# A change to a kernel

A Trainium2 kernel in raw Bass. Each change is traced through the code before it is run; then its result is given, and at the end why.

## The inputs

From the reference program:

~~~python
D_MODEL = 1024
BATCH = 1
SEQ = 2048
DEPTH = 1
DEC_BATCH = 1
DEC_SEQ = 64
PAST_LEN = 128
CHUNK = 64
EPS = 1e-6
NEG_INF = -1e30
MLA_HEADS = 8
MLA_NOPE = 64
MLA_ROPE = 32
MLA_V = 64
Q_LORA = 256
KV_LORA = 128
ROPE_BASE = 10000.0
MLA_SCALE = 1.0 / math.sqrt(MLA_NOPE + MLA_ROPE)
Q_BLOCK = 128
SWA_HEADS = 8
SWA_KV_HEADS = 2
SWA_GROUP = SWA_HEADS // SWA_KV_HEADS
SWA_HEAD_DIM = 64
WINDOW = 128
WIN_CHUNKS = WINDOW // CHUNK
SWA_SCALE = 1.0 / math.sqrt(SWA_HEAD_DIM)
N_BUCKETS = 32
MAX_DISTANCE = 128
D_FF = 2816
CONV_W = 3
MLA_WIDTH = MLA_HEADS * MLA_V
SWA_WIDTH = SWA_HEADS * SWA_HEAD_DIM
SWA_KV_WIDTH = SWA_KV_HEADS * SWA_HEAD_DIM
D_MIX = MLA_WIDTH + SWA_WIDTH
D_IN = Q_LORA + KV_LORA + MLA_ROPE + SWA_WIDTH + 2 * SWA_KV_WIDTH
IN_SPLIT_POINTS = (Q_LORA, Q_LORA + KV_LORA, Q_LORA + KV_LORA + MLA_ROPE,
                   Q_LORA + KV_LORA + MLA_ROPE + SWA_WIDTH,
                   Q_LORA + KV_LORA + MLA_ROPE + SWA_WIDTH + SWA_KV_WIDTH)
def setup_inputs(seed: int = 0) -> dict:
    key = jax.random.key(seed)
    ks = jax.random.split(key, 32)
    f32 = jnp.float32
    def nrm(k, shape, scale):
        return jax.random.normal(k, shape, f32) * scale
    def gain(k, n):
        return 1.0 + 0.05 * jax.random.normal(k, (DEPTH, n), f32)
    return {
        "x_prompt": nrm(ks[0], (BATCH, SEQ, D_MODEL), 1.0),
        "x_sample": nrm(ks[1], (DEC_BATCH, DEC_SEQ, D_MODEL), 1.0),
        "cache_mla_ckv": nrm(ks[2], (DEPTH, DEC_BATCH, PAST_LEN, KV_LORA), 1.0),
        "cache_mla_kpe": nrm(ks[3], (DEPTH, DEC_BATCH, PAST_LEN, MLA_ROPE), 1.0),
        "cache_swa_k": nrm(ks[4], (DEPTH, DEC_BATCH, WINDOW, SWA_KV_HEADS, SWA_HEAD_DIM), 1.0),
        "cache_swa_v": nrm(ks[5], (DEPTH, DEC_BATCH, WINDOW, SWA_KV_HEADS, SWA_HEAD_DIM), 1.0),
        "state_ffn_conv": nrm(ks[6], (DEPTH, DEC_BATCH, CONV_W - 1, 2 * D_FF), 1.0),
        "rel_bias": nrm(ks[7], (N_BUCKETS, SWA_HEADS), 0.2),
        "g_attn_pre": gain(ks[8], D_MODEL),
        "g_attn_post": gain(ks[9], D_MODEL),
        "g_ffn_pre": gain(ks[10], D_MODEL),
        "g_ffn_post": gain(ks[11], D_MODEL),
        "w_in": nrm(ks[12], (DEPTH, D_MODEL, D_IN), D_MODEL ** -0.5),
        "g_q": gain(ks[13], Q_LORA),
        "w_uq": nrm(ks[14], (DEPTH, Q_LORA, MLA_HEADS * (MLA_NOPE + MLA_ROPE)), Q_LORA ** -0.5),
        "g_kv": gain(ks[15], KV_LORA),
        "w_ukv": nrm(ks[16], (DEPTH, KV_LORA, MLA_HEADS * (MLA_NOPE + MLA_V)), KV_LORA ** -0.5),
        "swa_sinks": nrm(ks[17], (DEPTH, SWA_HEADS), 0.5),
        "w_out": nrm(ks[18], (DEPTH, D_MIX, D_MODEL), D_MIX ** -0.5),
        "w_up": nrm(ks[19], (DEPTH, D_MODEL, 2 * D_FF), D_MODEL ** -0.5),
        "conv_w": nrm(ks[20], (DEPTH, CONV_W, 2 * D_FF), CONV_W ** -0.5),
        "conv_b": nrm(ks[21], (DEPTH, 2 * D_FF), 0.01),
        "w_down": nrm(ks[22], (DEPTH, D_FF, D_MODEL), D_FF ** -0.5),
    }
def setup_inputs(seed=0):
    import zlib
    import numpy as np
    out = dict(_drawn_inputs(seed))
    spreads = {}
    factors = {'swa_sinks': 8.0, 'conv_b': 6.622}
    for name, (base, spread) in spreads.items():
        noise = np.random.default_rng([zlib.crc32(name.encode()), seed]).standard_normal(out[name].shape)
        drawn = base * np.exp(spread * noise) if base else spread * noise
        out[name] = __import__('jax').numpy.asarray(drawn.astype(out[name].dtype))
    for name, factor in factors.items():
        out[name] = (out[name] * factor).astype(out[name].dtype)
    return out
~~~

## The kernel

This version passes the check below. Parts that the changes do not touch are left out, as marked.

~~~python
from contextlib import ExitStack
import concourse.bass as bass
from concourse import mybir
ALU = mybir.AluOpType
ACT = mybir.ActivationFunctionType
F32 = mybir.dt.float32
F32R = mybir.dt.float32r
AX_X = mybir.AxisListType.X
P = 128
D_MODEL = 1024
SEQ = 2048
DEC = 64
PAST = 128
# ... lines 14 to 17 left out
NOPE = 64
ROPE = 32
V_DIM = 64
# ... lines 21 to 23 left out
MLA_SCALE = 1.0 / (NOPE + ROPE) ** 0.5
# ... lines 25 to 33 left out
KD = D_MODEL // P
KF = D_FF // P
BLOCKS = 5
TB = 424
TL = TOK - (BLOCKS - 1) * TB
TLP = TL - DEC
HALF = KF // 2
IN_TILES = 10
N_REL = WINDOW + 2 * CHUNK - 1
def project_inputs(nc, d):
    with ExitStack() as ctx:
        def sb(name, shape, dt=F32):
            return ctx.enter_context(nc.sbuf_tensor(name, shape, dt))
        def sem(name):
            return ctx.enter_context(nc.semaphore(name))
        SLOTS = 4
        RAWS = 2
        RING = 4
        NX = 24
        w_raw = sb("pi_w_raw", [P, RAWS, KD, P])
        w_hi = sb("pi_w_hi", [P, SLOTS, KD, P], F32R)
        w_lo = sb("pi_w_lo", [P, SLOTS, KD, P], F32R)
        x_raw = sb("pi_x_raw", [P, KD, TB])
        x_hi = sb("pi_x_hi", [P, 2, KD, TB], F32R)
        x_lo = sb("pi_x_lo", [P, 2, KD, TB], F32R)
        sq = sb("pi_sq", [P, 2, TB])
        zeros = sb("pi_zeros", [P, WINDOW])
        ones = sb("pi_ones", [P, P])
        ss = sb("pi_ss", [P, TB])
        rms = sb("pi_rms", [P, 2, TB])
# ... lines 64 to 70 left out
        gx = sb("pi_gx", [P, KD])
        eps_col = sb("pi_eps", [P, 1])
# ... lines 73 to 77 left out
        old_raw = sb("pi_old_raw", [P, PAST])
        old_hi = sb("pi_old_hi", [P, PAST], F32R)
        old_lo = sb("pi_old_lo", [P, PAST], F32R)
        turn = sb("pi_turn", [P, 2, TB])
        turned = sb("pi_turned", [P, 2, TB])
        ring = sb("pi_ring", [P, RING, 2, 512], F32R)
        acc = ctx.enter_context(nc.psum_tensor("pi_acc", [P, 2, 512], F32))
        st = ctx.enter_context(nc.psum_tensor("pi_st", [P, 2, 512], F32))
# ... lines 86 to 93 stand in the diff
        wx_hi_made = sem("pi_wx_hi_made")
        wx_split = sem("pi_wx_split")
        w_hi_made = sem("pi_w_hi_made")
        w_split = sem("pi_w_split")
        chunk_done = sem("pi_chunk_done")
        acc_free = sem("pi_acc_free")
        x_hi_made = sem("pi_x_hi_made")
        x_split = sem("pi_x_split")
        sq_made = sem("pi_sq_made")
        sq_added = sem("pi_sq_added")
        summed = [sem("pi_summed0"), sem("pi_summed1"), sem("pi_summed2")]
        rms_made = [sem("pi_rms0"), sem("pi_rms1"), sem("pi_rms2")]
# ... lines 106 to 125 left out
        block = ctx.enter_context(nc.Block())
        TILES = IN_TILES * BLOCKS
        def cols(b):
            return TB * b, TB if b < BLOCKS - 1 else TL
        PER = [("nope", i) for i in range(4)] + [("rope", g) for g in range(2)] + \
# ... lines 131 to 137 stand in the diff
            if b > 0:
                for e in after[j]:
                    one(b - 1, e)
        def last_expansions(one):
            for e in range(len(PER)):
                one(BLOCKS - 1, e)
            for e in range(len(OLD)):
                one(BLOCKS, e)
        def item(b, e):
            return PER[e] if b < BLOCKS else OLD[e]
# ... lines 148 to 151 left out
            return 10 * b + e + 1
        def width(b, e):
            kind, _ = item(b, e)
            if kind in ("value", "old value"):
                return (cols(b)[1] // 4 if kind == "value" else PAST), 512
# ... lines 157 to 169 stand in the diff
                if b >= 2:
                    sp.wait_ge(ex_free, bank(b - 2, 6))
                for g in range(4):
                    sp.dma_start(rope[32 * g:32 * g + 32, b % 2, :, 0:n],
                                 d["rope_rows"][:, :, col:col + n]).then_inc(rope_in[b % 2], 16)
            def head_cols(lo, hi):
                return d["w_head"][:, :, lo:hi].rearrange("h p c -> p h c")
            for t in range(RAWS, SLOTS + 1):
                load_w(t)
            sp.wait_ge(made, 2)
            sp.dma_start(d["k_scr"][:, 0:WINDOW], zeros[:, 0:WINDOW]).then_inc(tail_out, 16)
            load_rope(0)
            sp.dma_start(old_raw[:], d["cache_ckv"]).then_inc(old_in, 16)
            def wx(lo, hi):
# ... lines 184 to 196 stand in the diff
                kind, i = item(b, e)
                _, slot, _ = place(b, e)
                rows, n = width(b, e)
                if kind == "rope":
# ... lines 201 to 203 left out
                c0 = cols(b)[0] if b < BLOCKS else TOK
# ... lines 205 to 215 left out
            for b in range(BLOCKS):
                col, n = cols(b)
                last = b == BLOCKS - 1
                for j in range(IN_TILES):
                    g = j % 2
                    t = IN_TILES * b + j
# ... lines 222 to 237 stand in the diff
                        sp.wait_ge(staged, 6 * b + j - 3)
                    if 4 <= j < 8:
                        sp.dma_start(d["q_scr"][j - 4][:, col:col + n], stage[:, g, 0:n]).then_inc(stored[g], 16)
                    if j == 8:
# ... lines 242 to 244 left out
                    if last and j >= 8:
# ... lines 246 to 249 left out
                    if j == 5 and b >= 1 and not last:
                        load_rope(b + 1)
            last_expansions(keep)
            sp.wait_ge(kpe_stored, 16 * BLOCKS)
            sp.wait_ge(ckv_stored, 16 * BLOCKS)
            for g in range(2):
                sp.wait_ge(stored[g], 16 * 3 * BLOCKS)
            total = len(PER) * BLOCKS + len(OLD)
            for s in range(RING):
                sp.wait_ge(ring_out[s], 16 * len(range(s, total, RING)))
# ... lines 260 to 271 stand in the diff
                    act.wait_ge(rstd_made[1], b + 1)
                act.activation(rms[:, min(kind, 1), 0:n], st[:, min(kind, 1), 0:n], ACT.Sqrt, bias=eps_col[:, 0:1],
# ... lines 274 to 283 stand in the diff
                _, slot, uses = place(b, e)
                rows, n = width(b, e)
                if kind in ("value", "old value"):
                    return
                if uses:
                    act.wait_ge(ring_out[slot], 16 * uses)
                if kind == "rope":
                    act.wait_ge(turn_done, 2 * b + i + 1)
                    src = turned[:, i, 0:n]
                else:
# ... lines 294 to 311 stand in the diff
                for j in range(IN_TILES):
                    t = IN_TILES * b + j
                    if t + SLOTS - 1 < TILES and t > 0:
                        w_hi_of(t + SLOTS - 1)
                    if j == 0 and b > 0:
                        root(0, b, n, D_MODEL)
                    if 1 <= j <= KD and not last:
                        x_tile(b + 1, j - 1, 1 - par)
                    if j == 2:
# ... lines 321 to 333 stand in the diff
                            act.wait_ge(lat_done, 3 * b + m + 1)
                            act.activation(lat_hi[:, m, 0:n], lat[:, m, 0:n], ACT.Copy).then_inc(lat_hi_made, 1)
                    expansions(b, j, split_high)
            last_expansions(split_high)
        @block.gpsimd
        def _(pool):
# ... lines 340 to 360 stand in the diff
                dve.wait_ge(x_hi_made, 8 * b + k + 1)
                dve.scalar_tensor_tensor(out=x_lo[:, par, k], in0=x_raw[:, k, 0:TB], scalar=gx[:, k:k + 1],
                                         in1=x_hi[:, par, k].bitcast(F32), op0=ALU.mult,
                                         op1=ALU.subtract).then_inc(x_split, 1)
            def invert(kind, b, n):
                dve.wait_ge(rms_made[kind], b + 1)
                dve.reciprocal(rstd[:, min(kind, 1), 0:n], rms[:, min(kind, 1), 0:n]).then_inc(rstd_made[kind], 1)
                dve.wait_ge(rstd_made[kind], b + 1)
            def rope_low(b, i):
# ... lines 370 to 372 left out
                dve.tensor_tensor(ring[:, slot, 1, 0:w], turned[:, i, 0:w], ring[:, slot, 0, 0:w].bitcast(F32),
                                  ALU.subtract).then_inc(turn_lo, 1)
            def split_low(b, e):
# ... lines 376 to 385 left out
                if kind == "rope":
# ... lines 387 to 391 left out
                    for part in range(2):
                        dve.wait_ge(ex_done, first + part + 1)
                        dve.tensor_tensor(turn[:, part, 0:n], ex[:, (first + part) % 4, 0:n],
                                          rope[:, b % 2, part, 0:n], ALU.mult).then_inc(ex_free, 1)
# ... lines 396 to 401 left out
                dve.wait_ge(ring_hi, highs(b, e))
                dve.tensor_tensor(ring[0:rows, slot, 1, 0:n], ex[0:rows, bank(b, e) % 4, 0:n],
                                  ring[0:rows, slot, 0, 0:n].bitcast(F32), ALU.subtract).then_inc(ex_free, 1)
            def split_low_in_turn(b, e):
# ... lines 406 to 424 stand in the diff
                def product_times_rstd(j, out, sem_, rows=slice(0, P)):
                    dve.wait_ge(chunk_done, IN_TILES * b + j + 1)
                    dve.tensor_tensor(out, acc[rows, j % 2, 0:n], rstd[rows, 0, 0:n], ALU.mult).then_inc(sem_, 1)
                for j in range(IN_TILES):
                    g = j % 2
                    t = IN_TILES * b + j
                    if t + SLOTS - 1 < TILES and t > 0:
                        w_lo_of(t + SLOTS - 1)
                    if j == 0 and b > 0:
                        invert(0, b, n)
                    if j < 2:
                        product_times_rstd(j, lat[:, j, 0:n], acc_free)
                    if 1 <= j <= KD and not last:
                        x_tile(b + 1, j - 1, 1 - par)
# ... lines 439 to 442 left out
                    if j == 3:
                        if b:
                            dve.wait_ge(kpe_stored, 16 * b)
                        product_times_rstd(3, kp[64:P, 0, 0:n], kp_made, slice(64, P))
# ... lines 447 to 455 left out
                                          ALU.add).then_inc(kpe_made, 1)
                    if j >= 4:
                        if 3 * b + (j - 4) // 2:
                            dve.wait_ge(stored[g], 16 * (3 * b + (j - 4) // 2))
# ... lines 460 to 476 stand in the diff
                                              ALU.subtract).then_inc(lat_split, 1)
                    expansions(b, j, split_low_in_turn)
            last_expansions(split_low_in_turn)
        @block.tensor
        def _(pe):
            pe.wait_ge(made, 3)
            def total(kind, parts, n):
                for m, part in enumerate(parts):
                    mm = pe.matmul(st[:, min(kind, 1), 0:n], ones[:], part, start=(m == 0), stop=(m == len(parts) - 1))
                mm.then_inc(summed[kind], 1)
            def three(out, lhs_hi, lhs_lo, rhs_hi, rhs_lo, first=True, last=True):
                pe.matmul(out, lhs_hi, rhs_hi, start=first, stop=False)
                pe.matmul(out, lhs_hi, rhs_lo, start=False, stop=False)
                return pe.matmul(out, lhs_lo, rhs_hi, start=False, stop=last)
            def from_queries(out, at, step, n):
                for m in range(2):
                    mm = three(out, wx_hi[:, at + step * m], wx_lo[:, at + step * m], lat_hi[:, m, 0:n],
                               lat_lo[:, m, 0:n], m == 0, m == 1)
                return mm
            def expand(b, e):
                kind, i = item(b, e)
                rows, n = width(b, e)
                if e == 0:
                    if b == 0:
                        pe.wait_ge(wx_split, 4)
                    if b < BLOCKS:
                        pe.wait_ge(lat_split, 3 * b + 3)
                at = bank(b, e)
                for part in range(2 if kind == "rope" else 1):
                    if at + part >= 4:
                        pe.wait_ge(ex_free, at + part - 3)
                    out = ex[0:rows, (at + part) % 4, 0:n]
                    if kind == "nope":
                        mm = from_queries(out, i, 4, n)
                    elif kind == "rope":
                        mm = from_queries(out, 8 + 4 * part + i, 2, n)
                    elif kind == "key":
                        mm = three(out, wx_hi[:, 16 + i], wx_lo[:, 16 + i], lat_hi[:, 2, 0:n], lat_lo[:, 2, 0:n])
                    elif kind == "old key":
                        mm = three(out, wx_hi[:, 16 + i], wx_lo[:, 16 + i], old_hi[:], old_lo[:])
                    else:
                        vw_hi = wx_hi[:, 20:24].rearrange("p a c -> p (a c)")
                        vw_lo = wx_lo[:, 20:24].rearrange("p a c -> p (a c)")
                        if kind == "value":
                            c = slice(i * rows, (i + 1) * rows)
                            mm = three(out, lat_hi[:, 2, c], lat_lo[:, 2, c], vw_hi, vw_lo)
                        else:
                            mm = three(out, old_hi[:], old_lo[:], vw_hi, vw_lo)
                    mm.then_inc(ex_done, 1)
            for b in range(BLOCKS):
                n, par = cols(b)[1], b % 2
# ... lines 528 to 554 stand in the diff
                    expansions(b, j, expand)
            last_expansions(expand)
def window_attention(nc, d, ahead):
    with ExitStack() as ctx:
        def sb(name, shape, dt=F32):
            return ctx.enter_context(nc.sbuf_tensor(name, shape, dt))
        def sem(name):
            return ctx.enter_context(nc.semaphore(name))
# ... lines 563 to 587 left out
        sc = ctx.enter_context(nc.psum_tensor("wa_sc", [P, 4, 2, W2], F32))
        tr = ctx.enter_context(nc.psum_tensor("wa_tr", [P, 2, 4, P], F32))
        ov = ctx.enter_context(nc.psum_tensor("wa_ov", [P, HEADS, SWA_DIM], F32))
        tt = ctx.enter_context(nc.psum_tensor("wa_tt", [P, 4, P], F32))
        const_in = sem("wa_const_in")
# ... lines 593 to 651 left out
        def _(sp):
            sp.dma_start(ident[:], d["identity"]).then_inc(const_in, 16)
            sp.dma_start(onehot[:], d["onehot"]).then_inc(const_in, 16)
            sp.dma_start(rel[:], d["rel_bias"]).then_inc(const_in, 16)
            sp.dma_start(sink[:], d["sinks"]).then_inc(const_in, 16)
# ... lines 657 to 687 left out
            def store(t, p, n):
                sp.wait_ge(out_copied, t + 3)
                cols = bass.ds(t * P, P) if n == P else slice(SEQ, TOK)
# ... lines 691 to 704 left out
        def _(pool):
# ... lines 706 to 709 left out
            for g in range(2):
                pool.memset(ahead["v"][:, g, :, V_DIM * (1 - g):V_DIM * (2 - g)], 1.0).then_inc(rows_set, 1)
# ... lines 712 to 716 left out
        def _(pe):
            pe.wait_ge(const_in, 64)
# ... lines 719 to 725 left out
            def front(t, p, n):
                keys = W2 if n == P else WINDOW + DEC
                pe.wait_ge(qkv_in[p], 48 * nth(t, p) if n == P else 48 * (NT // 2) + 64)
                for q in range(4):
                    pe.wait_ge(biased, 4 * t + q + 1)
                    for e in range(2):
                        h = 2 * q + e
                        rows = slice(0, 64) if h < SWA_GROUP else slice(64, P)
                        mm = pe.matmul(sc[0:n, q, e, 0:keys], q_t[rows, p, h % 4, 0:n], k_t[rows, p, 0:keys],
                                       start=True, stop=True)
                    mm.then_inc(sc_done, 1)
# ... lines 737 to 745 left out
            def back(t, p, n):
                keys = (P, P if n == P else DEC)
                for g in range(4):
                    pe.wait_ge(exp_done, 8 * t + 2 * g + 2)
                    pe.wait_ge(tr_copied, 4 * t + g + 1)
                    for m in range(4):
                        half = m % 2
                        mm = pe.transpose(tr[0:keys[half], g % 2, m, 0:n],
                                          prob[0:n, p, 2 * g + m // 2, half * P:half * P + keys[half]],
                                          ident[0:n, 0:n])
                    mm.then_inc(tr_done, 1)
# ... lines 757 to 761 left out
            def values(t, p, n, keys, g):
# ... lines 763 to 768 left out
                for m in range(4):
                    h, half = 2 * g + m // 2, m % 2
                    kv = h // SWA_GROUP * SWA_DIM
                    src = ((v[:, 1 - p], v[:, p]) if n == P else (v_cache, v_new))[half]
                    mm = pe.matmul(ov[0:n, h], probT[0:keys[half], g, m, 0:n],
                                   src[0:keys[half], kv:kv + SWA_DIM], start=(half == 0), stop=(half == 1))
                if g == 3:
                    mm.then_inc(ov_done, 1)
            def tail(t, p, n):
# ... lines 778 to 780 left out
                for m in range(4):
                    mm = pe.transpose(tt[:, m, 0:n], out[0:n, p, 2 * m:2 * m + 2].rearrange("p a b -> p (a b)"),
                                      ident[0:n, 0:n])
                mm.then_inc(out_turned, 1)
            walk(pe, front, back, tail)
        @block.scalar
        def _(act):
# ... lines 788 to 799 left out
            def keep_v(t, p, n):
                act.wait_ge(v_turned, t + 1)
                act.activation((v[:, p] if n == P else v_new)[0:n], tt[0:n, 0, :], ACT.Copy).then_inc(v_copied, 1)
            def back(t, p, n):
                for g in range(4):
                    act.wait_ge(tr_done, 4 * t + g + 1)
                    act.activation(probT[:, g], tr[:, g % 2], ACT.Copy).then_inc(tr_copied, 1)
                if n == P:
                    keep_v(t + 1, 1 - p, P if not (isinstance(t, int) and t == NT - 1) else DEC)
            def tail(t, p, n):
                act.wait_ge(out_turned, t + 1)
                act.wait_ge(att_out[p], 16 * nth(t, p))
                act.activation(outT[:, p, :, 0:n], tt[:, :, 0:n], ACT.Copy).then_inc(out_copied, 1)
            def late():
                act.wait_ge(ahead["in"], 32)
                for g in range(2):
                    act.activation(ahead["k"][64:96, g, 0], ahead["kpe"][64:96], ACT.Copy).then_inc(high_made, 1)
            walk(act, front, back, tail, back_first=True, late=late)
        @block.vector
        def _(dve):
            dve.sem_inc(biased, 4)
            dve.sem_inc(normed, 1)
            dve.wait_ge(const_in, 64)
# ... lines 823 to 860 left out
            def late():
                for g in range(2):
                    dve.wait_ge(high_made, g + 1)
                    dve.tensor_tensor(ahead["k"][64:96, g, 1], ahead["kpe"][64:96],
                                      ahead["k"][64:96, g, 0].bitcast(F32), ALU.subtract)
            walk(dve, front, back, tail, late=late)
def latent_attention(nc, d, ahead):
    with ExitStack() as ctx:
        def sb(name, shape, dt=F32):
            return ctx.enter_context(nc.sbuf_tensor(name, shape, dt))
        def sem(name):
            return ctx.enter_context(nc.semaphore(name))
        def psum(name, shape):
            return ctx.enter_context(nc.psum_tensor(name, shape, F32))
        UQ = 512
        QT = UQ // P
        KR = NOPE + ROPE + 1
# ... lines 878 to 885 left out
        part = sb("la_part", [P, 2, QT, 6])
# ... lines 887 to 924 left out
        first_tile = [tiles.index((pos, 0)) for pos in range(len(ORDER))]
        last_tile = [first_tile[pos] + len(key_tiles(u)) - 1 for pos, u in enumerate(ORDER)]
        first_chunk = [chunks.index((pos, 0)) for pos in range(len(ORDER))]
# ... lines 928 to 952 left out
        def out_rows(p):
            return slice(p * V_DIM, (p + 1) * V_DIM)
# ... lines 955 to 957 left out
        def walk(eng, prologue, step, tail):
            prologue()
            def pair(i, last):
                for p in range(2):
                    for s in range(NKT):
                        step(i, p, s, not (last and p == 1))
# ... lines 964 to 1003 left out
        def _(pool):
            for g in range(2):
                pool.memset(part[:, g], LOW).then_inc(prep, 1)
# ... lines 1007 to 1017 left out
        def _(pe):
# ... lines 1019 to 1028 left out
            def max_row(i, p, pos):
# ... lines 1030 to 1032 left out
                for t in range(QT if ORDER[pos] < 4 else 1):
                    mm = pe.transpose(mt[0:1, t * P:(t + 1) * P], top[:, (5 * p + pos) % 2, t:t + 1], ident[:])
                mm.then_inc(mt_done, 1)
            def score_tile(i, p, s):
# ... lines 1037 to 1044 left out
                for term, (a, b) in enumerate(((0, 0), (0, 1), (1, 0))):
                    mm = pe.matmul(out, k[0:KR, p, a, c0:c0 + keys], q[0:KR, p, b, n0 + off:n0 + n],
                                   start=(term == 0), stop=(term == 2))
                mm.then_inc(sc_done, 1)
            def value_tile(i, p, s):
# ... lines 1050 to 1055 left out
                if diag:
                    pe.wait_ge(masked, 2 * len(diagonal) * i + len(diagonal) * p + diagonal.index(s) + 1)
# ... lines 1058 to 1085 left out
        def _(act):
            def row(i, p, pos):
# ... lines 1088 to 1090 left out
                act.activation(q[96:97, p, 0, n0:n0 + n], mt[0:1, 0:n], ACT.Copy, scale=-1.0).then_inc(row_set, 1)
            def exp_tile(i, p, s):
# ... lines 1093 to 1098 left out
                act.activation(prob[0:keys, (NKT * p + s) % RING, off:n], sc[0:keys, s % 3, off:n], ACT.Exp,
                               scale=MLA_SCALE).then_inc(exp_done, 1)
            def keep_output(i, p, pos):
# ... lines 1102 to 1104 left out
                act.activation(raw[:, pos, 0:n], ov[:, (5 * p + pos) % 2, 0:n], ACT.Copy).then_inc(ov_kept, 1)
# ... lines 1106 to 1125 left out
        def _(dve):
            dve.wait_ge(prep, 3)
            def maximum(i, p, pos, m):
# ... lines 1129 to 1134 left out
                op = dve.tensor_reduce(part[0:rows, par, t, slot:slot + 1], sx[0:rows, bank, 0:seen], AX_X, ALU.max)
                if diag:
                    op = dve.tensor_reduce(part[64:P, par, t, 0:1], sx[64:P, bank, seen:n], AX_X, ALU.max)
                op.then_inc(sx_free, 1)
            def maxima(i, p, pos):
# ... lines 1140 to 1142 left out
                dve.tensor_reduce(top[0:rows, par, 0:count], part[0:rows, par, 0:count, 0:slots], AX_X,
                                  ALU.max).then_inc(top_done, 1)
            def invert(i, p, pos, t, n_parts):
                y, n = unit_no(i, p, pos), cols(ORDER[pos])[1]
                if t == 0:
                    ge(dve, normed, y)
                    dve.wait_ge(ov_kept, y + 1)
                span = slice(t * P, min(n, (t + 1) * P))
                op = dve.reciprocal(rec[out_rows(p), span], raw[out_rows(1 - p), pos, span])
                if t == n_parts - 1:
                    op.then_inc(rec_done, 1)
# ... lines 1154 to 1168 left out
            def step(i, p, s, more):
                for pos, m in plan(s, more):
                    maxima_after(*(following(i, p) if pos in OF_NEXT else (i, p)), pos, m)
                for i_, p_, pos, t, n in norms(i, p, s):
                    invert(i_, p_, pos, t, n)
                    if t == n - 1:
                        norm(i_, p_, pos)
            def tail():
                for t in range(4):
                    invert(LAST, 1, len(ORDER) - 1, t, 4)
                norm(LAST, 1, len(ORDER) - 1)
            walk(dve, prologue, step, tail)
def mix_and_ffn(nc, d):
    with ExitStack() as ctx:
        def sb(name, shape, dt=F32):
            return ctx.enter_context(nc.sbuf_tensor(name, shape, dt))
        def sem(name):
            return ctx.enter_context(nc.semaphore(name))
        w_raw = sb("mf_w_raw", [P, 2, HALF, P])
        w_hi = sb("mf_w_hi", [P, 2, HALF, P], F32R)
        w_lo = sb("mf_w_lo", [P, 2, HALF, P], F32R)
# ... lines 1190 to 1203 left out
        sq = sb("mf_sq", [P, 2, TB])
        ss = sb("mf_ss", [P, 2, TB])
        rms = sb("mf_rms", [P, TB])
        rstd = sb("mf_rstd", [P, 2, TB])
        zeros = sb("mf_zeros", [P, TB])
        ones = sb("mf_ones", [P, P])
# ... lines 1210 to 1212 left out
        eps_col = sb("mf_eps", [P, 1])
        acc = ctx.enter_context(nc.psum_tensor("mf_acc", [P, 2, 512], F32))
        st = ctx.enter_context(nc.psum_tensor("mf_st", [P, 512], F32))
        const_in = sem("mf_const_in")
        prep = sem("mf_prep")
        w_in = [sem("mf_w_in0"), sem("mf_w_in1")]
        att_in = sem("mf_att_in")
        att_first = [sem(f"mf_att_first{k}") for k in range(KD // 2)]
        x_in = sem("mf_x_in")
        w_hi_made = sem("mf_w_hi_made")
        w_split = sem("mf_w_split")
        chunk_done = sem("mf_chunk_done")
# ... lines 1225 to 1227 left out
        sq_made = sem("mf_sq_made")
        sq_added = sem("mf_sq_added")
        summed = sem("mf_summed")
        rms_made = sem("mf_rms_made")
# ... lines 1232 to 1271 left out
        def walk(eng, do):
# ... lines 1273 to 1326 left out
            def down_projection(B):
# ... lines 1328 to 1330 left out
                for i in range(KD // 2):
                    for e in range(4):
                        dd, half = e // 2, e % 2
# ... lines 1334 to 1384 left out
        def _(sp):
            def begin():
                sp.dma_start(w_raw[:, 0, 0:KD], d["w_out"][0]).then_inc(w_in[0], 16)
                for k in range(0, KD, 2):
                    sp.dma_start(y[:, k:k + 2, 0:TB], d["att"][:, k:k + 2, 0:TB]).then_inc(att_first[k // 2], 16)
                sp.dma_start(w_raw[:, 1, 0:KD], d["w_out"][1]).then_inc(w_in[1], 16)
                sp.dma_start(eps_col[:], d["eps"]).then_inc(const_in, 16)
                sp.dma_start(gains[:], d["gains"]).then_inc(const_in, 16)
                sp.dma_start(conv_w[:], d["conv_w"]).then_inc(const_in, 16)
                sp.dma_start(conv_b[:], d["conv_b"]).then_inc(const_in, 16)
                sp.dma_start(halo_s[:], d["conv_state"]).then_inc(const_in, 16)
                sp.dma_start(x1[:, 0:KD], d["x"][:, :, 0:TB]).then_inc(x_in, 16)
            def load_att(col, n):
                sp.dma_start(y[:, :, 0:n], d["att"][:, :, bass.ds(col, n)]).then_inc(att_in, 16)
            def look(cp, g, kind, idx):
                sp.wait_ge(w_split, cp + g + 1)
                if kind == "out":
                    sp.dma_start(w_raw[:, g, 0:KD], d["w_out"][bass.ds(2 * idx + g, 1)]
                                 .rearrange("o p k m -> p (o k) m")).then_inc(w_in[g], 16)
                elif kind == "up":
                    sp.dma_start(w_raw[:, g, 0:KD], d["w_up"][bass.ds(2 * idx + g, 1)]
                                 .rearrange("o p k m -> p (o k) m")).then_inc(w_in[g], 16)
                else:
                    sp.dma_start(w_raw[:, g], d["w_down"][2 * idx + g]).then_inc(w_in[g], 16)
# ... lines 1409 to 1411 left out
            def load_next(B, prev):
# ... lines 1413 to 1417 left out
                sp.dma_start(x1[:, bass.ds(B.next.par * KD, KD), 0:B.next.n],
                             d["x"][:, :, bass.ds(B.next.col, B.next.n)]).then_inc(x_in, 16)
            def end(B):
# ... lines 1421 to 1423 left out
                sp.wait_ge(y_made, KD * BLOCKS)
                sp.dma_start(d["y"][:, :, B.col:B.col + B.n], y[:, :, 0:B.n]).then_inc(y_out, 16)
                sp.wait_ge(y_out, 16 * BLOCKS)
# ... lines 1427 to 1429 left out
        def _(pool):
            def begin():
                pool.memset(zeros[:], 0.0).then_inc(prep, 1)
                pool.memset(ones[:], 1.0).then_inc(prep, 1)
                pool.memset(halo[:], 0.0).then_inc(prep, 1)
                pool.wait_ge(prep, 3)
                pool.sem_inc(sq_added, 2)
            def add_square(kind, slot, sqi, n, first, norm):
                if first and not (isinstance(norm, int) and norm == 0):
                    pool.wait_ge(summed, norm)
# ... lines 1440 to 1457 left out
        def _(pe):
            def begin():
                pe.wait_ge(prep, 3)
            def chunk(g, c, t, rhs_hi, rhs_lo, n, count, first, last, wait_k=None):
# ... lines 1462 to 1464 left out
                for k in range(count):
                    if wait_k:
                        wait_k(k)
                    for m, (w, x) in enumerate(((w_hi, rhs_hi), (w_hi, rhs_lo), (w_lo, rhs_hi))):
                        mm = pe.matmul(acc[:, t_bank[0], 0:n], w[:, g, k], x[:, k, 0:n],
# ... lines 1470 to 1482 left out
            def down_mm(B, i, dd, half, c, t):
# ... lines 1484 to 1486 left out
                part = slice(half * HALF, (half + 1) * HALF)
# ... lines 1488 to 1495 left out
        def _(act):
            def w_hi_of(g, load, count):
                act.wait_ge(w_in[g], 16 * load)
                act.activation(w_hi[:, g, 0:count], w_raw[:, g, 0:count], ACT.Copy).then_inc(w_hi_made, 1)
# ... lines 1500 to 1526 left out
            def invert(kind, idx, n):
                act.wait_ge(summed, idx + 1)
                act.activation(rms[:, 0:n], st[:, 0:n], ACT.Sqrt, bias=eps_col[:, 0:1],
                               scale=1.0 / D_MODEL).then_inc(rms_made, 1)
# ... lines 1531 to 1571 left out
        def _(dve):
            def w_lo_of(c, g, count):
                dve.wait_ge(w_hi_made, c + 1)
                dve.tensor_tensor(w_lo[:, g, 0:count], w_raw[:, g, 0:count], w_hi[:, g, 0:count].bitcast(F32),
                                  ALU.subtract).then_inc(w_split, 1)
# ... lines 1577 to 1590 left out
            def invert(kind, idx, n):
                dve.wait_ge(rms_made, idx + 1)
                dve.reciprocal(rstd[:, kind, 0:n], rms[:, 0:n]).then_inc(rstd_made, 1)
                dve.wait_ge(rstd_made, idx + 1)
# ... lines 1595 to 1653 left out
def load_head(sp, d, ahead, i, g):
# ... lines 1655 to 1657 left out
    half = slice(V_DIM * g, V_DIM * (g + 1))
# ... lines 1659 to 1662 left out
    for part in range(2):
# ... lines 1664 to 1667 left out
def encoder_layer(nc, d):
# ... lines 1669 to 1673 left out
    with ExitStack() as ctx:
        ahead = {"in": ctx.enter_context(nc.semaphore("ahead_in")),
                 "head_in": [ctx.enter_context(nc.semaphore(f"ahead_head_in{g}")) for g in range(2)]}
# ... lines 1677 to 1682 left out
def constants():
    import numpy as np
    half = ROPE // 2
# ... lines 1686 to 1738 left out
        "w_in": w_in_tiles,
# ... lines 1740 to 1794 left out
~~~

## The check

Each version is built for the chip and then run in the instruction-level simulator with its race detector on. The run must end, and the outputs must be finite and agree with the reference within bounds. A version can fail by a data race, a semaphore race, a deadlock, NaN or inf, wrong values, a read of memory that it has not written, or a refusal by the build. The simulator fills memory that was never written with NaN and refuses most reads of bytes that still belong to an earlier tile.

## Change 1, to the kernel above

~~~diff
--- before.py
+++ after.py
@@ -86,8 +86,14 @@
         ex = ctx.enter_context(nc.psum_tensor("pi_ex", [P, 4, 512], F32))
         const_in = sem("pi_const_in")
         made = sem("pi_made")
+        table_in = sem("pi_table_in")
         w_in = [sem(f"pi_w_in{s}") for s in range(RAWS)]
         x_in = sem("pi_x_in")
+        x_first = [sem(f"pi_x_first{k}") for k in range(KD // 2)]
+        gx_in = sem("pi_gx_in")
+        w_first = [sem("pi_w_first0"), sem("pi_w_first1")]
+        first_sq = sem("pi_first_sq")
+        first_summed = sem("pi_first_summed")
         rope_in = [sem("pi_rope_in0"), sem("pi_rope_in1")]
         wx_in = sem("pi_wx_in")
         old_in = sem("pi_old_in")
@@ -131,7 +137,7 @@
               [("key", i) for i in range(4)] + [("value", c) for c in range(4)]
         OLD = [("old key", i) for i in range(4)] + [("old value", 0)]
         BANKS = 16
-        after = [[0], [1, 2], [3], [4, 5], [6], [7, 8], [9], [10, 11], [12, 13], []]
+        after = [[0, 1], [2, 3], [4], [5, 6], [7], [8, 9], [10, 11], [12, 13], [], []]
         def bank(b, e):
             return BANKS * b + e + max(0, min(e - 4, 2))
         def expansions(b, j, one):
@@ -157,13 +163,17 @@
             return P, (cols(b)[1] if b < BLOCKS else PAST)
         @block.sync
         def _(sp):
-            sp.dma_start(gx[:], d["g_attn_pre"]).then_inc(const_in, 16)
+            sp.dma_start(w_raw[:, 0, 0:KD // 2], d["w_in"][0][:, 0:KD // 2]).then_inc(w_first[0], 16)
+            sp.dma_start(x_raw[:, 0:2, 0:TB], d["x"][:, 0:2, 0:TB]).then_inc(x_first[0], 16)
+            sp.dma_start(gx[:], d["g_attn_pre"]).then_inc(gx_in, 16)
+            sp.dma_start(x_raw[:, 2:4, 0:TB], d["x"][:, 2:4, 0:TB]).then_inc(x_first[1], 16)
+            sp.dma_start(w_raw[:, 0, KD // 2:KD], d["w_in"][0][:, KD // 2:KD]).then_inc(w_first[1], 16)
+            for k in range(4, KD, 2):
+                sp.dma_start(x_raw[:, k:k + 2, 0:TB], d["x"][:, k:k + 2, 0:TB]).then_inc(x_first[k // 2], 16)
+            sp.dma_start(w_raw[:, 1], d["w_in"][1]).then_inc(w_in[1], 16)
             sp.dma_start(glat[:], d["g_lat"]).then_inc(const_in, 16)
-            sp.dma_start(x_raw[:, :, 0:TB], d["x"][:, :, 0:TB]).then_inc(x_in, 16)
-            for t in range(RAWS):
-                sp.dma_start(w_raw[:, t], d["w_in"][t]).then_inc(w_in[t], 16)
             def load_w(t):
-                sp.wait_ge(w_split, t - RAWS + 1)
+                sp.wait_ge(w_split, t - RAWS + 2)
                 sp.dma_start(w_raw[:, t % RAWS], d["w_in"][t % IN_TILES]).then_inc(w_in[t % RAWS], 16)
             def load_rope(b):
                 col, n = cols(b)
@@ -184,13 +194,14 @@
                 return wx_raw[:, lo:hi].rearrange("p a (h c) -> p (a h) c", h=2 if hi - lo == 4 else 4)
             for m in range(2):
                 sp.dma_start(wx(4 * m, 4 * m + 4), head_cols(m * P, m * P + NOPE)).then_inc(wx_in, 16)
-            sp.wait_ge(wx_split, 1)
-            for m in range(2):
-                sp.dma_start(wx(2 * m, 2 * m + 2), head_cols(m * P + NOPE, m * P + NOPE + ROPE)).then_inc(wx_in, 16)
-                sp.dma_start(wx(4 + 2 * m, 6 + 2 * m), head_cols(m * P + NOPE + ROPE, m * P + P)).then_inc(wx_in, 16)
-            sp.wait_ge(wx_split, 2)
-            sp.dma_start(wx(0, 4), head_cols(2 * P, 2 * P + NOPE)).then_inc(wx_in, 16)
-            sp.dma_start(wx(4, 8), head_cols(2 * P + NOPE, 2 * P + NOPE + V_DIM)).then_inc(wx_in, 16)
+            def more_wx(part):
+                sp.wait_ge(wx_split, part)
+                for m in range(2 if part == 1 else 0):
+                    sp.dma_start(wx(2 * m, 2 * m + 2), head_cols(m * P + NOPE, m * P + NOPE + ROPE)).then_inc(wx_in, 16)
+                    sp.dma_start(wx(4 + 2 * m, 6 + 2 * m), head_cols(m * P + NOPE + ROPE, m * P + P)).then_inc(wx_in, 16)
+                if part == 2:
+                    sp.dma_start(wx(0, 4), head_cols(2 * P, 2 * P + NOPE)).then_inc(wx_in, 16)
+                    sp.dma_start(wx(4, 8), head_cols(2 * P + NOPE, 2 * P + NOPE + V_DIM)).then_inc(wx_in, 16)
             sp.dma_start(d["swa_k_s"][:, 0:WINDOW - DEC], d["cache_k"][:, DEC:WINDOW]).then_inc(tail_out, 16)
             sp.dma_start(d["swa_v_s"][:, 0:WINDOW - DEC], d["cache_vT"][:, DEC:WINDOW]).then_inc(tail_out, 16)
             def keep(b, e):
@@ -222,16 +233,20 @@
                     if t + 5 < TILES:
                         load_w(t + 5)
                     if j == 0 and not last:
-                        sp.wait_ge(sq_made, 8 * b + 8)
+                        if b:
+                            sp.wait_ge(sq_made, 8 * b)
+                        else:
+                            sp.wait_ge(first_sq, KD)
                         sp.wait_ge(x_split, 8 * b + 8)
                         sp.dma_start(x_raw[:, :, 0:TB], d["x"][:, :, col + TB:col + 2 * TB]).then_inc(x_in, 16)
-                    if j == 1 and not last:
-                        if b == 0:
-                            load_rope(1)
+                    if b == 0 and j == 1:
+                        load_rope(1)
+                    if b == 0 and j in (4, 6):
+                        more_wx(j // 2 - 1)
                     if j == 4:
                         sp.wait_ge(kpe_made, b + 1)
                         sp.dma_start(d["kpe"][:, col:col + n], kp[64:96, 0, 0:n]).then_inc(kpe_stored, 16)
-                    if j == 6:
+                    if j == 8:
                         sp.wait_ge(lat_done, 3 * b + 3)
                         sp.dma_start(d["ckv"][:, col:col + n], lat[:, 2, 0:n]).then_inc(ckv_stored, 16)
                     if j >= 4:
@@ -260,12 +275,25 @@
             sp.wait_ge(tail_out, 16 * 7)
         @block.scalar
         def _(act):
-            act.wait_ge(const_in, 32)
+            act.wait_ge(made, 3)
+            act.activation(rms[:, 0, 0:1], eps_col[:, 0:1], ACT.Copy).then_inc(table_in, 1)
             def w_hi_of(t):
-                act.wait_ge(w_in[t % RAWS], 16 * (t // RAWS + 1))
+                act.wait_ge(w_in[t % RAWS], 16 * (t // RAWS + t % 2))
                 if t >= SLOTS:
                     act.wait_ge(chunk_done, t - SLOTS + 1)
                 act.activation(w_hi[:, t % SLOTS], w_raw[:, t % RAWS], ACT.Copy).then_inc(w_hi_made, 1)
+            def first_w_hi(half):
+                part = slice(half * KD // 2, (half + 1) * KD // 2)
+                act.wait_ge(w_first[half], 16)
+                act.activation(w_hi[:, 0, part], w_raw[:, 0, part], ACT.Copy).then_inc(w_hi_made, 1)
+            def first_x_tile(k):
+                if k == 0:
+                    act.wait_ge(gx_in, 16)
+                act.wait_ge(x_first[k // 2], 16)
+                act.activation(x_hi[:, 0, k], x_raw[:, k, 0:TB], ACT.Copy, scale=gx[:, k:k + 1]).then_inc(x_hi_made, 1)
+                if k >= 2:
+                    act.wait_ge(first_summed, k - 1)
+                act.activation(sq[:, k % 2, 0:TB], x_raw[:, k, 0:TB], ACT.Square).then_inc(first_sq, 1)
             def root(kind, b, n, width):
                 act.wait_ge(summed[kind], b + 1)
                 if kind == 2:
@@ -274,10 +302,12 @@
                                scale=1.0 / width).then_inc(rms_made[kind], 1)
             def x_tile(b, k, par):
                 if k == 0:
-                    act.wait_ge(x_in, 16 * b + 16)
+                    act.wait_ge(x_in, 16 * b)
                 act.activation(x_hi[:, par, k], x_raw[:, k, 0:TB], ACT.Copy, scale=gx[:, k:k + 1]).then_inc(x_hi_made, 1)
-                if k >= 2 or b:
-                    act.wait_ge(sq_added, 7 * b + (max(1, k - 2) if k >= 2 else k - 1))
+                if b == 1 and k < 2:
+                    act.wait_ge(first_summed, KD - 1 + k)
+                else:
+                    act.wait_ge(sq_added, 7 * (b - 1) + (max(1, k - 2) if k >= 2 else k - 1))
                 act.activation(sq[:, k % 2, 0:TB], x_raw[:, k, 0:TB], ACT.Square).then_inc(sq_made, 1)
             def split_high(b, e):
                 kind, i = item(b, e)
@@ -294,18 +324,22 @@
                     act.wait_ge(ex_done, bank(b, e) + 1)
                     src = ex[0:rows, bank(b, e) % 4, 0:n]
                 act.activation(ring[0:rows, slot, 0, 0:n], src, ACT.Copy).then_inc(ring_hi, 1)
-            for t in range(SLOTS - 1):
-                w_hi_of(t)
+            first_w_hi(0)
             for k in range(KD):
-                x_tile(0, k, 0)
-            for s in range(3):
+                first_x_tile(k)
+                if k == 1:
+                    first_w_hi(1)
+                if k == 4:
+                    w_hi_of(1)
+            root(0, 0, TB, D_MODEL)
+            w_hi_of(2)
+            w_hi_of(3)
+            def wx_hi_of(s):
                 act.wait_ge(wx_in, (32, 96, 128)[s])
                 act.activation(wx_hi[:, 8 * s:8 * s + 8], wx_raw[:], ACT.Copy).then_inc(wx_hi_made, 1)
-                if s == 0:
-                    w_hi_of(SLOTS - 1)
-                    root(0, 0, TB, D_MODEL)
-            act.wait_ge(old_in, 16)
-            act.activation(old_hi[:], old_raw[:], ACT.Copy).then_inc(wx_hi_made, 1)
+                if s == 2:
+                    act.wait_ge(old_in, 16)
+                    act.activation(old_hi[:], old_raw[:], ACT.Copy).then_inc(wx_hi_made, 1)
             for b in range(BLOCKS):
                 col, n = cols(b)
                 last, par = b == BLOCKS - 1, b % 2
@@ -321,13 +355,15 @@
                         for m in range(2):
                             act.wait_ge(acc_free, 10 * b + m + 1)
                             act.activation(lat_sq[:, m, 0:n], lat[:, m, 0:n], ACT.Square).then_inc(lat_sq_made, 1)
-                    if j == 4:
+                    if b == 0 and j in (3, 5, 8):
+                        wx_hi_of((3, 5, 8).index(j))
+                    if j == 5:
                         root(1, b, n, Q_LORA)
                         act.wait_ge(acc_free, 10 * b + 3)
                         act.activation(lat_sq[:, 0, 0:n], lat[:, 2, 0:n], ACT.Square).then_inc(lat_sq_made, 1)
-                    if j == 5:
+                    if j == 7:
                         root(2, b, n, KV_LORA)
-                    if j == 9:
+                    if j == 8:
                         if b:
                             act.wait_ge(ex_done, BANKS * b)
                         for m in range(3):
@@ -340,21 +376,25 @@
             pool.memset(zeros[:], 0.0).then_inc(made, 1)
             pool.memset(ones[:], 1.0).then_inc(made, 1)
             pool.memset(eps_col[:], EPS).then_inc(made, 1)
-            for b in range(BLOCKS):
+            for b in range(1, BLOCKS):
                 n = cols(b)[1]
-                if b:
+                if b > 1:
                     pool.wait_ge(summed[0], b)
                 for k in range(1, KD):
-                    pool.wait_ge(sq_made, 8 * b + k + 1)
+                    pool.wait_ge(sq_made, 8 * (b - 1) + k + 1)
                     if k > 1:
-                        pool.wait_ge(sq_added, 7 * b + k - 1)
+                        pool.wait_ge(sq_added, 7 * (b - 1) + k - 1)
                     pool.tensor_tensor(ss[:, 0:n], sq[:, k % 2, 0:n], sq[:, 0, 0:n] if k == 1 else ss[:, 0:n],
                                        ALU.add).then_inc(sq_added, 1)
         @block.vector
         def _(dve):
-            dve.wait_ge(const_in, 32)
+            def first_w_lo(half):
+                part = slice(half * KD // 2, (half + 1) * KD // 2)
+                dve.wait_ge(w_hi_made, half + 1)
+                dve.tensor_tensor(w_lo[:, 0, part], w_raw[:, 0, part], w_hi[:, 0, part].bitcast(F32),
+                                  ALU.subtract).then_inc(w_split, 1)
             def w_lo_of(t):
-                dve.wait_ge(w_hi_made, t + 1)
+                dve.wait_ge(w_hi_made, t + 2)
                 dve.tensor_tensor(w_lo[:, t % SLOTS], w_raw[:, t % RAWS], w_hi[:, t % SLOTS].bitcast(F32),
                                   ALU.subtract).then_inc(w_split, 1)
             def x_tile(b, k, par):
@@ -406,19 +446,24 @@
                 if b < BLOCKS and e == 6:
                     rope_low(b, 1)
                 split_low(b, e)
-            for t in range(SLOTS - 1):
-                w_lo_of(t)
+            first_w_lo(0)
+            dve.wait_ge(gx_in, 16)
             for k in range(KD):
                 x_tile(0, k, 0)
-            for s in range(3):
+                if k == 1:
+                    first_w_lo(1)
+                if k == 4:
+                    w_lo_of(1)
+            invert(0, 0, TB)
+            w_lo_of(2)
+            w_lo_of(3)
+            def wx_lo_of(s):
                 dve.wait_ge(wx_hi_made, s + 1)
                 dve.tensor_tensor(wx_lo[:, 8 * s:8 * s + 8], wx_raw[:], wx_hi[:, 8 * s:8 * s + 8].bitcast(F32),
                                   ALU.subtract).then_inc(wx_split, 1)
-                if s == 0:
-                    w_lo_of(SLOTS - 1)
-                    invert(0, 0, TB)
-            dve.wait_ge(wx_hi_made, 4)
-            dve.tensor_tensor(old_lo[:], old_raw[:], old_hi[:].bitcast(F32), ALU.subtract).then_inc(wx_split, 1)
+                if s == 2:
+                    dve.wait_ge(wx_hi_made, 4)
+                    dve.tensor_tensor(old_lo[:], old_raw[:], old_hi[:].bitcast(F32), ALU.subtract).then_inc(wx_split, 1)
             for b in range(BLOCKS):
                 col, n = cols(b)
                 last, par = b == BLOCKS - 1, b % 2
@@ -460,17 +505,21 @@
                         product_times_rstd(j, stage[:, g, 0:n], staged)
                         dve.wait_ge(staged, 6 * b + j - 3)
                         dve.sem_inc(acc_free, 1)
-                    if j == 4:
+                    if b == 0 and j in (3, 5, 8):
+                        wx_lo_of((3, 5, 8).index(j))
+                    if j == 5:
+                        if b == 0:
+                            dve.wait_ge(const_in, 16)
                         invert(1, b, n)
                         for m in range(2):
                             dve.scalar_tensor_tensor(out=lat[:, m, 0:n], in0=lat[:, m, 0:n], scalar=glat[:, m:m + 1],
                                                      in1=rstd[:, 1, 0:n], op0=ALU.mult,
                                                      op1=ALU.mult).then_inc(lat_done, 1)
-                    if j == 5:
+                    if j == 7:
                         invert(2, b, n)
                         dve.scalar_tensor_tensor(out=lat[:, 2, 0:n], in0=lat[:, 2, 0:n], scalar=glat[:, 2:3],
                                                  in1=rstd[:, 1, 0:n], op0=ALU.mult, op1=ALU.mult).then_inc(lat_done, 1)
-                    if j == 9:
+                    if j == 8:
                         for m in range(3):
                             dve.wait_ge(lat_hi_made, 3 * b + m + 1)
                             dve.tensor_tensor(lat_lo[:, m, 0:n], lat[:, m, 0:n], lat_hi[:, m, 0:n].bitcast(F32),
@@ -528,27 +577,34 @@
                 for j in range(IN_TILES):
                     t = IN_TILES * b + j
                     g, s = j % 2, t % SLOTS
-                    pe.wait_ge(w_split, t + 1)
+                    if t:
+                        pe.wait_ge(w_split, t + 2)
                     if t >= 2:
                         pe.wait_ge(acc_free, t - 1)
                     for k in range(KD):
+                        if t == 0 and k % (KD // 2) == 0:
+                            pe.wait_ge(w_split, k // (KD // 2) + 1)
                         if j == 0:
                             pe.wait_ge(x_split, 8 * b + k + 1)
                         for m, (w, x) in enumerate(((w_hi, x_hi), (w_hi, x_lo), (w_lo, x_hi))):
                             mm = pe.matmul(acc[:, g, 0:n], w[:, s, k], x[:, par, k, 0:n],
                                            start=(k == 0 and m == 0), stop=(k == KD - 1 and m == 2))
-                    mm.then_inc(chunk_done, 1)
-                    if j == 0:
-                        pe.wait_ge(sq_added, 7 * b + 7)
-                        if b:
-                            pe.wait_ge(rms_made[0], b)
+                        if k == KD - 1:
+                            mm.then_inc(chunk_done, 1)
+                        if t == 0:
+                            pe.wait_ge(first_sq, k + 1)
+                            mm = pe.matmul(st[:, 0, 0:n], ones[:], sq[:, k % 2, 0:n], start=(k == 0), stop=(k == KD - 1))
+                            mm.then_inc(first_summed if k < KD - 1 else summed[0], 1)
+                    if j == 0 and b:
+                        pe.wait_ge(sq_added, 7 * b)
+                        pe.wait_ge(rms_made[0], b)
                         total(0, [ss[:, 0:n]], n)
-                    if j == 3:
+                    if j == 4:
                         pe.wait_ge(lat_sq_made, 3 * b + 2)
                         if b:
                             pe.wait_ge(rms_made[2], b)
                         total(1, [lat_sq[:, 0, 0:n], lat_sq[:, 1, 0:n]], n)
-                    if j == 5:
+                    if j == 6:
                         pe.wait_ge(lat_sq_made, 3 * b + 3)
                         pe.wait_ge(rms_made[1], b + 1)
                         total(2, [lat_sq[:, 0, 0:n]], n)
~~~

### Trace

1. The hunks in order.
   - Semaphores: adds `table_in`, `x_first[0..3]`, `gx_in`, `w_first[0..1]`, `first_sq`, `first_summed`.
   - `after`: expansions move one position earlier.
   - SP start: tile 0 and x block 0 load in pieces, and `load_w` waits one higher.
   - SP `more_wx`: later wx loads move into the loop.
   - SP loop: the x reload waits on `first_sq` or `sq_made`; the ckv store moves to j = 8.
   - ACT start: table warm-up into `rms`, `first_w_hi`, `first_x_tile`, new `w_in` counts.
   - ACT `x_tile`: new `x_in`, `first_summed` and `sq_added` counts.
   - ACT prologue and loop: reordered; roots at j = 5 and 7, latent split at j = 8.
   - Pool: squares of block 0 dropped, counts shifted by one block.
   - DVE: `first_w_lo`, `w_lo_of` one higher, same reordering.
   - PE: tile 0 waits on half weights and sums the squares straight into `st[:, 0]`.

2. Weight counts. Tile 0 now gives two increments each of `w_hi_made` and `w_split`, one per half. Tile t is therefore complete at t + 2. DVE waits `t + 2`, and PE waits `t + 2` for t > 0 and `k // 4 + 1` for t = 0. `load_w(2)` waits 2 - 2 + 2 = 2, both halves of tile 0 split. `load_w(3)` waits 3 (tile 1) and `load_w(4)` waits 4 (tile 2). These agree.

3. `w_in` counts: `16 * (t // RAWS + t % 2)`. `w_in[0]` no longer counts tile 0, so t = 2 waits 16 and t = 4 waits 32. On `w_in[1]`, t = 1 waits 16 and t = 3 waits 32. Each is the full total of the loads issued so far on that semaphore, and the next load into the slot follows the split. This closes.

4. Does the prologue run through? ACT waits `made` 3, from the three Pool memsets, then copies `eps_col` into one column of `rms`. `root(0, ...)` rewrites that column on the same engine, whose queue the Trainium skill's PSUM page calls strict FIFO, and only after PE has consumed later ACT results. ACT reads `gx` after `gx_in` 16 and `x_raw` after `x_first[k // 2]` 16. DVE reads `x_raw` after `x_hi_made`, so the landing is ordered for it too, and it waits `gx_in` itself. The four `x_first` semaphores carry one DMA each, so no two DMAs share a count.

5. Squares of block 0. ACT writes `sq[:, k % 2]` and increments `first_sq`. PE waits `first_sq` k + 1, then runs `pe.matmul(st[:, 0, 0:n], ones[:], sq[:, k % 2, 0:n], ...)`. For k >= 2 ACT waits `first_summed` k - 1. At k = 2 that is 1, the matmul over square 0 done; at k = 7 it is 6, the matmul over square 5 done. The slot reuse is right. `st[:, 0]` and `acc[:, 0]` are separate 2 KiB banks (512 fp32), so the two open accumulation groups do not clear each other's bits. The operands are F32 in SBUF with a PSUM output, legal for TensorE.

6. Any circular wait here? PE at k needs `x_split` k + 1 and `first_sq` k + 1. ACT at k needs `first_summed` k - 1, from PE at k - 2. DVE at k needs `x_hi_made`, plus tile 0's second half after k = 1 and `w_hi_made` 3 for `w_lo_of(1)` after k = 4; PE wants tile 0's second half at k = 4. ACT's `w_hi_of(1)` after k = 4 waits only a DMA with no gate. After k = 7 `summed[0]` reaches 1 and `root(0, 0, ...)` and `invert` proceed. `w_hi_of(2)` needs `load_w(2)`, which waits `w_split` 2, already met. `w_hi_of(3)` needs `w_split` 3, from DVE's `w_lo_of(1)`. The prologue completes.

7. How far does `first_summed` count? The only increment is `mm.then_inc(first_summed if k < KD - 1 else summed[0], 1)` under `if t == 0`. With `KD = 1024 // 128 = 8`, k = 0..6 give seven increments and k = 7 goes to `summed[0]`. t is 0 only once. The semaphore is created by this diff, so no unchanged left-out line can increment it. Its final value is 7.

8. Who waits on it later? ACT `x_tile`: `if b == 1 and k < 2: act.wait_ge(first_summed, KD - 1 + k)`. It is called as `x_tile(b + 1, j - 1, 1 - par)` for 1 <= j <= 8 in block b. In block 0 at j = 1 that is `x_tile(1, 0, 1)`, waiting 7 + 0 = 7. That value is met once the matmul over square 6 is done, which is the last reader of `sq[:, 0]`.

9. In block 0 at j = 2 the call is `x_tile(1, 1, 1)`, waiting 7 + 1 = 8. The intent is that the matmul over square 7, the last reader of `sq[:, 1]`, has finished. That completion is counted on `summed[0]`, not on `first_summed`, which stays at 7. Is the branch perhaps skipped? `last` is false for b = 0 since BLOCKS is 5, and j = 2 lies in 1..KD, so it is taken. ACT blocks there for ever.

10. Does ACT get that far? At j = 1 `w_hi_of(4)` waits `w_in[0]` 32, from `load_w(4)` after `w_split` 4, which DVE gives with `w_lo_of(2)`. It also waits `chunk_done` 1, from tile 0. `x_tile(1, 0)` waits `x_in` 16; SP sends that load at j = 0 after `first_sq` 8 and `x_split` 8, both reached. Before it SP waits `w_split` 5 in `load_w(5)`, from `w_lo_of(3)`. At j = 2 `w_hi_of(5)` waits `w_in[1]` 48 from that load and `chunk_done` 2. All are reachable. SP's prologue no longer waits on `wx_split`, so it reaches its loop.

11. What stops behind ACT? Pool has `sq_made` at 1 and waits for 2. DVE waits `x_hi_made` for a later tile, and later `w_hi_made`. PE then stops on `w_split` and SP on `load_w`. The ACT wait is not in a cycle that another engine can release, since the target exceeds the total of all increments.

12. Remaining places. `after` still lists 0..13 once each, ending at j = 7, and ACT's `ex_done` wait of 16 * b before overwriting `lat_hi` matches bank(b - 1, 13) + 1 = 16 * b. Pool's shifted counts, 8(b - 1) and 7(b - 1), match the dropped block 0. PE's `sq_added` 7 * b at block b matches too. `more_wx(1)` at j = 4 follows DVE's split at j = 3, and `more_wx(2)` at j = 6 follows j = 5. None of these fails earlier. Some lines around the `kp` and `lat` writes are left out, but they lie on paths that cannot satisfy step 9.

13. Weighing: the accesses before the stop in steps 2 to 6 are ordered, with no race found. The wait for `first_summed` >= 8 against a total of 7 is met on every schedule, early in block 0. The forecast is a hang.

Verdict before the run: it deadlocks (chance of passing: 2 in 100).

### Result

The version deadlocked.

~~~text
DeadlockException: Deadlock detected!
simulate(): machine quiescent with 20 timeline(s) still parked — deadlock:
  The program has branches, so an instruction said to be still to come may never run.
  Core 0: ACT is stuck at I-509 (Activation, kernel.py:311): pi_first_summed (Sem114) is 7 and must be >= 8. Everything found on this core that adds to it has run; PE I-1892 (Matmult, kernel.py:5
~~~

## Trying a fix

Step 9 already found this: ACT is parked at `pi_first_summed` 7, needing 8, because `KD - 1 + k` reaches 8 at k = 1. The reader of `sq[:, 1]` counts on `summed[0]`, so that wait must name it. The message is cut at the PE instruction.

~~~diff
--- before.py
+++ after.py
@@ -305,6 +305,8 @@
                     act.wait_ge(x_in, 16 * b)
                 act.activation(x_hi[:, par, k], x_raw[:, k, 0:TB], ACT.Copy, scale=gx[:, k:k + 1]).then_inc(x_hi_made, 1)
-                if b == 1 and k < 2:
-                    act.wait_ge(first_summed, KD - 1 + k)
+                if b == 1 and k == 0:
+                    act.wait_ge(first_summed, KD - 1)
+                elif b == 1 and k == 1:
+                    act.wait_ge(summed[0], 1)
                 else:
                     act.wait_ge(sq_added, 7 * (b - 1) + (max(1, k - 2) if k >= 2 else k - 1))
~~~

The matmul over square 7 increments `summed[0]`, and `root(0, 0, ...)` already needs that 1, so the wait is reachable and orders the overwrite of `sq[:, 1]`. For k = 0 the old target 7 stays. Later increments of `summed[0]` come from PE in order, so the count is safe. The remaining risk is a fault in the shifted expansions or latent stores, partly among left-out lines, which the early stop hid; the printed counts agree. Chance of passing: 86 in 100.

The patched version passed the check.

The pass confirms that `summed[0]` is reachable at that wait and that nothing hidden fails the check. The patched version was not run on a chip. The patch cures the fault and gives up nothing. "so that wait must name it" is too strong: ACT's `root(0, 0, TB, D_MODEL)` has already waited for `summed[0]` 1, so dropping both block 1 waits would order the reuse as well.

## Why change 1 failed

The deciding rule comes from the code and the message: a wait above the total of all increments is never met. Before the change the same slot was protected by `sq_added`, which Pool raised for block 0's squares too, so ACT's wait in block 1 had increments to meet it.

The order of the reuse rests on the eighth matmul's increment. The Trainium skill's TensorE page says matmuls complete in program order, so all eight reads of `sq` are over before ACT writes it again. A chip would hang too on the version before the patch (not run), since the skill's debugging page lists an unsatisfiable semaphore wait among the causes of hangs.

The trace in hindsight. The trace's forecast was right. Steps 7 to 9 decided it.

Step 1 is too broad on `after`: by the two lists, expansions 0, 2, 5 and 8 keep their position, and the others move one earlier.

Step 11 is false in two places. "DVE waits `x_hi_made` for a later tile, and later `w_hi_made`": ACT raises `x_hi_made` to 10 before it parks, which meets DVE's wait at j = 2. At j = 3 `w_lo_of(6)` comes first and needs `w_hi_made` 8, which stands at 7. "PE then stops on `w_split`": `w_split` reaches 7, enough for tile 5. By the printed lines PE stops earlier, likely after tile 4, since left-out DVE lines free tile 2's bank, at `pe.wait_ge(lat_sq_made, 3 * b + 2)`, because ACT's squares follow the stuck call.

The deadlock settles that ACT reaches j = 2, and did not test what step 12 says of later positions. The patched version ran through them and passed, which agrees with that step.

To carry over. When the last of a series of increments is sent to a different semaphore, total what the first one can reach and compare it with every wait on it, especially waits offset by a loop index. Then look for an earlier wait on the same engine that already covers the reuse.
